# A change to a kernel

A Trainium2 kernel in raw Bass. Each change is traced through the code before it is run; then its result is given, and at the end why.

## The inputs

From the reference program:

~~~python
D_MODEL = 1024
BATCH = 1
SEQ = 1024
DEPTH = 1
N_BRANCHES = 4
BRANCH_WIDTH = D_MODEL // 4
RMS_EPS = 1e-6
CONV_WIDTH = 4
GLA_HEADS = 4
GLA_DV = BRANCH_WIDTH // GLA_HEADS
GLA_DK = GLA_DV // 2
GLA_RANK = 16
GLA_GATE_NORM = 16.0
GLA_CHUNK = 64
GLA_QK_W = GLA_HEADS * GLA_DK
GLA_V_W = GLA_HEADS * GLA_DV
LRU_WIDTH = BRANCH_WIDTH
LRU_BLOCKS = 4
LRU_C = 8.0
DIFF_HEADS = 4
DIFF_DV = BRANCH_WIDTH // DIFF_HEADS
DIFF_DH = DIFF_DV // 2
DIFF_QK_W = DIFF_HEADS * 2 * DIFF_DH
DIFF_V_W = DIFF_HEADS * DIFF_DV
Q_BLOCK = 128
GDN_HEADS = 4
GDN_DK = BRANCH_WIDTH // GDN_HEADS
GDN_DV = BRANCH_WIDTH // GDN_HEADS
GDN_CHUNK = 64
GDN_QK_W = GDN_HEADS * GDN_DK
GDN_V_W = GDN_HEADS * GDN_DV
IN_SPLITS = (GLA_QK_W, GLA_QK_W, GLA_V_W, GLA_V_W, 2 * GLA_RANK,
             LRU_WIDTH, LRU_WIDTH,
             DIFF_QK_W, DIFF_QK_W, DIFF_V_W,
             2 * GDN_QK_W + GDN_V_W, GDN_V_W, 4 * GDN_HEADS)
D_IN = sum(IN_SPLITS)
MEM_LEN = 256
XATTN_HEADS = 4
TOP_K = 2
~~~

The reference program's inputs, by name, type and shape:

~~~text
x: float32 [1, 1024, 1024]
mem: float32 [1, 256, 1024]
mix_norm: float32 [1, 1024]
w_in: float32 [1, 1024, 3120]
gla_lr_up: float32 [1, 2, 16, 128]
gla_lr_bias: float32 [1, 2, 128]
gla_norm: float32 [1, 64]
lru_conv_w: float32 [1, 4, 256]
lru_conv_b: float32 [1, 256]
lru_w_a: float32 [1, 2, 4, 64, 64]
lru_b_a: float32 [1, 2, 256]
lru_w_x: float32 [1, 2, 4, 64, 64]
lru_b_x: float32 [1, 2, 256]
lru_lambda: float32 [1, 2, 256]
diff_lq1: float32 [1, 32]
diff_lk1: float32 [1, 32]
diff_lq2: float32 [1, 32]
diff_lk2: float32 [1, 32]
diff_norm: float32 [1, 64]
gdn_conv_w: float32 [1, 4, 768]
gdn_a_log: float32 [1, 2, 4]
gdn_dt_bias: float32 [1, 2, 4]
gdn_norm: float32 [1, 64]
merge_w: float32 [1, 4, 1024, 1024]
merge_b: float32 [1, 4, 1024]
branch_up: float32 [1, 4, 256, 1024]
mix_out: float32 [1, 1024, 1024]
xattn_norm: float32 [1, 1024]
mem_norm: float32 [1, 1024]
xattn_wq: float32 [1, 1024, 1024]
xattn_wkv: float32 [1, 1024, 2048]
xattn_wo: float32 [1, 1024, 1024]
moe_norm: float32 [1, 1024]
moe_w_group: float32 [1, 1024, 4]
moe_b_group: float32 [1, 4]
moe_w_expert: float32 [1, 1024, 32]
moe_b_expert: float32 [1, 32]
moe_w1: float32 [1, 32, 1024, 512]
moe_w3: float32 [1, 32, 1024, 512]
moe_w2: float32 [1, 32, 512, 1024]
final_norm: float32 [1024]
~~~

## The kernel

This version passes the check below. Parts that the changes do not touch are left out, as marked.

~~~python
import math
from contextlib import ExitStack
import concourse.bass as bass
from concourse import mybir
P = 128
T = 1024
D = 1024
KT = D // P
TT = T // P
NH = 4
WS = 256.0
GSCALE = 1 / 16
NLAND = 4
PSCALE = 16.0
# ... lines 15 to 51 left out
    def mark(self, *key):
        self.n += 1
        assert key not in self.found, (self.name, key)
        self.found[key] = self.n
        return self.sem, 1
    def at(self, *key):
        if self.known is None:
            return self.sem, 1
        return self.sem, self.known[self.name][key]
    def last(self):
        return self.sem, self.n
def plan_panels(A):
# ... lines 64 to 72 left out
    def tm(name):
# ... lines 74 to 112 left out
def plan_schedule(panels):
    order = []
    at = [0]
# ... lines 116 to 144 left out
        for step in between:
# ... lines 146 to 172 left out
        more = u + 1 < NH * TT
# ... lines 174 to 178 left out
    gdn = [("fin", "diff")] + [None] * 10 + [("fin_tr", "diff")] + [None] * 6
    gdn += [("gdn_conv", "nq"), ("gdn_scal",)] + [None] * 5 + [("gdn_silu", "nq")] + [None] * 3 + [("gdn_ss", "nq")] + [None] * 4
# ... lines 181 to 187 stand in the diff
    early = {at: [x for p in ps for x in inv(0, p)] for at, ps in early.items()}
    gdn += [("gdn_a", 0, 0), None]
# ... lines 190 to 199 stand in the diff
            if i in (0, 1) and part in (1, 3, 5):
                gdn += inv(1, 3 * i + part // 2)
            if part == 2 and i and i + 1 < TT:
                gdn += [("gdn_back", 1)] * (i == 2) + [("gdn_load", i + 1)]
    dense("nq", "nk", "nv", *merge(2), between=gdn)
    dense("nz", between=[("fin", "gdn")])
    order.extend([("fin_gate", "gdn"), ("fin_tr", "gdn")])
# ... lines 207 to 214 left out
    last = 2 * NH - 1
# ... lines 216 to 233 left out
def build(nc, A, out, known):
# ... lines 235 to 245 left out
    with ExitStack() as ctx:
        def sem(name):
            return ctx.enter_context(nc.semaphore(name))
        def counter(name):
            if name not in counters:
                counters[name] = Counter(sem(name), name, known)
            return counters[name]
        SB = ctx.enter_context(nc.sbuf_tensor("arena", [P, 52992], F32))
        PS = ctx.enter_context(nc.psum_tensor("psum", [P, 8, 512], F32))
        def f32(off, *shape):
            n = 1
            for s in shape:
                n *= s
            v = SB[:, off:off + n]
            if len(shape) == 2:
                v = v.rearrange("p (a b) -> p a b", b=shape[1])
            if len(shape) == 3:
                v = v.rearrange("p (a b c) -> p a b c", b=shape[1], c=shape[2])
            return v
        def f16(off, *shape):
            n = 1
            for s in shape:
                n *= s
            v = SB[:, off:off + n // 2].bitcast(F16)
            if len(shape) == 2:
                v = v.rearrange("p (a b) -> p a b", b=shape[1])
            if len(shape) == 3:
                v = v.rearrange("p (a b c) -> p a b c", b=shape[1], c=shape[2])
            return v
        at = [0]
        def take(n):
            at[0] += n
# ... lines 278 to 284 stand in the diff
        small = take(3840 - at[0])
        H = (f16(take(4096), KT, T), f16(take(4096), KT, T))
        H_OFF = at[0] - 8192
        MG_OFF = take(8192)
        merged = f32(MG_OFF, KT, T)
        YP_OFF = take(4096)
        Y = [(f16(YP_OFF + 2048 * s, 2, T), f16(YP_OFF + 2048 * s + 1024, 2, T)) for s in range(2)]
        LAND = [f32(take(512), 2, 256) for _ in range(NLAND)]
        W = [(f16(take(1280), 10, 256), f16(take(1280), 10, 256)) for _ in range(2)]
# ... lines 294 to 296 left out
        BR = take(0)
# ... lines 298 to 363 left out
        NQ = f32(BR, 2, T)
        NK = f32(BR + 2048, 2, T)
        NKT = f32(BR + 4096, TT, 256)
# ... lines 367 to 373 stand in the diff
        NLT = [[f32(o + 1024 * d, NH, P) for d in range(2)] for o in LQ_OFF]
        NQT = [[f32(o + 1024 * d + 512, NH, P) for d in range(2)] for o in LQ_OFF]
        NX, NY, NZ_ = ([f32(UN + 2048 + 1536 * d + 512 * j, NH, P) for d in range(2)] for j in range(3))
        NKE, NKD, NWK, NQD, NVN = ([f32(UN + 5120 + 1280 * d + 256 * j, 2, P) for d in range(2)] for j in range(5))
# ... lines 378 to 390 left out
        n_beta = scol(64)
        n_la = scol(64)
        n_t = [scol(64) for _ in range(4)]
        n_eg = scol(192)
# ... lines 395 to 400 stand in the diff
        CD = n_cd.rearrange("p (d c t) -> p d c t", d=2, c=TT)
        FIN = {
            "gla": dict(o=GO, gate=GOGT, tmp=GTMP, row=R_GLAN, scale=1.0, times=1.0, y=1),
            "diff": dict(o=DO, gate=None, tmp=DTMP, row=R_DIFFN, scale=0.8 / PSCALE, times=PSCALE, y=0),
            "gdn": dict(o=NO, gate=NZT, tmp=NTMP, row=R_GDNN, scale=1.0, times=1.0, y=1),
# ... lines 406 to 423 left out
        SLOT = f32(o + 480, 2, TT)
# ... lines 425 to 453 left out
        def bc(ap, *shape):
            return ap.broadcast_to(list(shape))
        def heads(ap):
            return bc(ap.unsqueeze(2), P, NH, 64)
        def over(ap, n=NH):
            return bc(ap.unsqueeze(1), P, n, P)
# ... lines 460 to 565 left out
        def _(pe):
            for step in schedule:
                what = step[0]
                if what == "mm":
# ... lines 570 to 573 left out
                    bank = PS[:, n % 2, :]
# ... lines 575 to 586 left out
                    of = len(items) if kind[0] == "up" else len(items) // 4
# ... lines 588 to 653 left out
                elif what == "gla_s":
# ... lines 655 to 657 left out
                    cs = slice(c * P, c * P + P)
# ... lines 659 to 674 left out
                elif what == "gla_o":
# ... lines 676 to 678 left out
                    cs = slice(c * P, c * P + P)
                    bank = PS[:, 4 + i % 2, 0:256]
# ... lines 681 to 700 left out
                elif what == "diff_qk":
                    u = step[1]
                    h, qt = divmod(u, TT)
# ... lines 704 to 728 left out
                elif what == "diff_pv":
                    u = step[1]
                    h, qt = divmod(u, TT)
# ... lines 732 to 749 left out
                elif what == "gdn_tm":
# ... lines 751 to 753 left out
                    if s != "nq":
                        pe.wait_ge(*(v.at("norm", "nk") if s == "nk" else a.at("silu", "nv")))
                        for j in range(4):
                            pe.wait_ge(*(a.at("ln", "nk", j) if s == "nk" else a.at("tm", "nk", j)))
# ... lines 758 to 762 left out
                            tr.then_inc(*q.mark("tm", s, j))
# ... lines 764 to 771 left out
                elif what == "gdn_a":
# ... lines 773 to 775 left out
                    for d in range(2):
                        c = i if d == 0 else TT - 1 - i
                        cs = slice(c * P, c * P + P)
                        B0, B1, B2 = (PS[:, 2 + 3 * d + b, :].rearrange("p (h n) -> p h n", h=NH) for b in range(3))
                        if part == 0:
                            if i == 0 and d == 0:
                                pe.wait_ge(*counter("act_gdnp").at("tm", "nv", 3))
                                pe.wait_ge(*counter("act_gdnp").at("eg"))
                            pe.wait_ge(*po.at("tla", i, d))
                            if i:
                                pe.wait_ge(*a.at("dt", i - 1, d))
# ... lines 787 to 807 stand in the diff
                elif what == "gdn_c":
                    i, part = step[1:]
                    s = i % 2
                    q, v, a, po = (counter(f"{e}_gdn") for e in ("pe", "vec", "act", "pool"))
                    for d in range(2):
                        c = i if d == 0 else TT - 1 - i
                        B0, B1, B2 = (PS[:, 2 + 3 * d + b, :].rearrange("p (h n) -> p h n", h=NH) for b in range(3))
                        if part == 0:
# ... lines 816 to 818 left out
                            else:
                                pe.wait_ge(*v.at("qt", TT - 1, d))
                                pe.wait_ge(*a.at("diag", TT - 1, 0, 3))
                            pe.wait_ge(*po.at("lab", i, d))
                            for t in range(2):
                                mm = nc.tensor.matmul(B1[:, t, :], NWK[d][:, t, :], inc_b if d else inc_f, start=True, stop=True)
                            mm.then_inc(*q.mark("gbc", i, d))
                        if part in (0, 2):
                            if part == 0:
                                pe.wait_ge(*po.at("z", i, d))
# ... lines 829 to 839 stand in the diff
                                    mm = nc.tensor.matmul(B1[:, h, :], NZ_[d][:, h, :], NY[d][:, h, :], start=True, stop=True)
                                mm.then_inc(*q.mark("xy", i, d, lv))
# ... lines 842 to 860 stand in the diff
                                pe.wait_ge(*v.at("state", i - 1, d))
                            else:
# ... lines 863 to 867 left out
                        elif part == 6:
# ... lines 869 to 873 left out
                            pe.wait_ge(*v.at("qd", i, d))
                            for t in range(2):
# ... lines 876 to 882 stand in the diff
                elif what == "xattn_s":
                    g = step[1]
# ... lines 885 to 999 left out
        def _(sp):
            for step in schedule:
# ... lines 1002 to 1019 left out
                elif step[0] == "diff_stack":
# ... lines 1021 to 1027 left out
                    for m in range(2):
                        rows_of = slice(64 * (h % 2) + 32 * m, 64 * (h % 2) + 32 * m + 32)
                        for j in range(4):
                            to = slice(32 * j, 32 * j + 32)
# ... lines 1032 to 1079 left out
        def _(act):
            S = nc.scalar
            for step in schedule:
# ... lines 1083 to 1092 left out
                elif what == "evac":
# ... lines 1094 to 1097 left out
                    bank = PS[:, n % 2, :]
# ... lines 1099 to 1302 left out
                elif what == "fin_tr":
# ... lines 1304 to 1308 left out
                    for ft in range(2):
                        act.wait_ge(*counter("pe_fin").at("tr", br, ft))
                        S.activation(Y[slot][0][:, ft, :], PS[:, 2 + 2 * ft:4 + 2 * ft, :].rearrange("p a b -> p (a b)"),
                                     ACT.Copy).then_inc(*a.mark("yhi", br, ft))
# ... lines 1313 to 1328 left out
                elif what == "diff_tr":
# ... lines 1330 to 1334 left out
                    S.activation(DAT[u % 2][0][:, 4 * r:4 * r + 4, :], PS[:, 6 + r, :].rearrange("p (k n) -> p k n", k=4), ACT.Copy,
                                 scale=PSCALE).then_inc(*a.mark("at", u, r))
                elif what == "diff_pv":
                    u = step[1]
                    h, qt = divmod(u, TT)
# ... lines 1340 to 1354 left out
                elif what == "gdn_ss":
                    s = step[1]
                    a, v, q = counter("act_gdnp"), counter("vec_gdnp"), counter("pe_gdn")
                    if s != "nv":
# ... lines 1359 to 1365 left out
                        S.activation(NSQ, NSQ, ACT.Exp, scale=-0.5, bias=lneighth if s == "nq" else 0.0).then_inc(*a.mark("rn", s))
                elif what == "gdn_tm":
                    s = step[1]
                    a, v, q = counter("act_gdnp"), counter("vec_gdnp"), counter("pe_gdn")
                    if s != "nq":
                        for j in range(4):
                            act.wait_ge(*q.at("tm", s, j))
                            S.activation((NKT if s == "nk" else NVT)[:, 2 * j:2 * j + 2, :],
                                         PS[:, 2 + j, :].rearrange("p (c n) -> p c n", c=2), ACT.Copy).then_inc(*a.mark("tm", s, j))
                elif what == "gdn_scal":
# ... lines 1376 to 1378 left out
                    for d in range(2):
                        S.activation(BETA[:, d], ba[:, 0, d], ACT.Sigmoid).then_inc(*a.mark("beta", d))
                    act.wait_ge(*v.at("nabs"))
                    S.activation(n_t[1], n_t[1], ACT.Exp).then_inc(*a.mark("e"))
                    S.activation(n_al, rows[:, R_ALOG:R_ALOG + 8], ACT.Exp).then_inc(*a.mark("al"))
                elif what == "gdn_gam":
                    a, v = counter("act_gdnp"), counter("vec_gdnp")
                    act.wait_ge(*counter("pe_gdn").at("gam"))
                    S.activation(n_eg, PS[:, 6, 0:192], ACT.Exp).then_inc(*a.mark("eg"))
                elif what == "gdn_a":
# ... lines 1389 to 1397 left out
                    elif part == 2:
                        for d in range(2):
                            act.wait_ge(*(v.at("lt", i, 1) if d else q.at("l0", i)))
                            for b in range(4):
                                bp = slice(32 * b, 32 * b + 32)
                                src = NLT[i % 2][1][bp] if d else PS[bp, 3, :].rearrange("p (h n) -> p h n", h=NH)
                                S.activation(GDIAG[i // 4][bp, 8 * (i % 4) + 4 * d:8 * (i % 4) + 4 * d + 4, :], src[:, :, bp], ACT.Copy)                                    .then_inc(*a.mark("diag", i, d, b))
                elif what == "gdn_c":
                    i, part = step[1:]
                    a, v, q = (counter(f"{e}_gdn") for e in ("act", "vec", "pe"))
                    for d in range(2):
                        c = i if d == 0 else TT - 1 - i
                        if part == 0:
                            act.wait_ge(*q.at("gbc", i, d))
                            if i < 2:
# ... lines 1413 to 1418 stand in the diff
                                .then_inc(*a.mark("wk", i, d))
                        elif part == 6 and i < 4:
                            act.wait_ge(*q.at("o", i, d))
                            S.activation(NO[:, c, :], PS[:, 2 + 3 * d, 0:256], ACT.Copy).then_inc(*a.mark("o", i, d))
                elif what == "gdn_out":
                    i = step[1]
                    act.wait_ge(*counter("vec_gdn").at("qt", i, 1))
                    S.dma_start(A["gdn_lq"][i], LQ[i % 2]).then_inc(lq_out[i % 2], 16)
                elif what == "gdn_ship":
                    b = step[1]
                    act.wait_ge(*counter("act_gdn").at("diag", 4 * b + 3, 1, 3))
                    S.dma_start(A["gdn_diag"][b].rearrange("u (p c) -> p u c", c=32), GDIAG[b]).then_inc(diag_out[b], 16)
                elif what == "gdn_read":
# ... lines 1432 to 1438 stand in the diff
                    act.wait_ge(*counter("vec_gdn").at("inv", b))
                    for n, m in enumerate((NU[b], NUT[b])):
                        S.dma_start(A["gdn_inv"][b, n].rearrange("u (b f) -> (u b) f", b=4), m.rearrange("p r c -> p (r c)")).then_inc(inv_out[b], 16)
                elif what == "gdn_load":
                    i = step[1]
                    s = i % 2
                    q = counter("pe_gdn")
                    act.wait_ge(lq_out[s], 16 * TT // 2)
# ... lines 1447 to 1454 stand in the diff
                    for n in range(2):
                        S.dma_start(XZC[s][:, 8 * n:8 * n + 8, :],
                                    A["gdn_inv"][i // 4, n, 8 * (i % 4):8 * (i % 4) + 8].rearrange("u (p c) -> p u c", c=32)).then_inc(lq_in[s], 16)
                elif what == "x_again":
                    act.wait_ge(*counter("pe_fin").at("tr", "gdn", 1))
# ... lines 1460 to 1462 left out
                elif what == "merged_pair":
                    a = counter("act_pair")
                    for k in [step[1]]:
                        act.wait_ge(*counter("pool_merge").at(g_of["up", 3, k, 1]))
                        S.activation(MP[0][:, k, :], merged[:, k, :], ACT.Copy, scale=0.5 / WS).then_inc(*a.mark("merged", k))
# ... lines 1468 to 1471 left out
                elif what == "xattn_s":
                    g = step[1]
                    a, v, q = (counter(f"{e}_xattn") for e in ("act", "vec", "pe"))
                    for j in range(4):
# ... lines 1476 to 1478 left out
                        S.activation(XP[g % 2][:, j, :], PS[:, 2 + j // 2, (j % 2) * 256:(j % 2) * 256 + 256], ACT.Exp,
                                     scale=1 / 16, bias=x_mx[g % 2][:, j:j + 1], accum_out=x_l[g % 2][:, j:j + 1])\
                            .then_inc(*a.mark("p", g, j))
                elif what == "xattn_t":
                    g = step[1]
                    a, v, q = (counter(f"{e}_xattn") for e in ("act", "vec", "pe"))
                    for m in range(2):
# ... lines 1486 to 1488 left out
                        S.activation(XPT[g % 2][0][:, m, :], PS[:, 4 + m, :], ACT.Copy).then_inc(*a.mark("pt", g, m))
# ... lines 1490 to 1505 left out
            def silu(e):
                act.wait_ge(pe_a1, e + 1)
                after(act, vec_g, e)
                S.activation(SL, PS[:, 2, :], ACT.Silu, scale=1 / WS).then_inc(act_sl, 1)
            def x_copy(e, s):
                for half in range(2):
                    act.wait_ge(pe_xt, 2 * e + 1 + half)
                    S.activation(XT[s][0][:, 4 * half:4 * half + 4, :], PS[:, half, :].rearrange("p (k n) -> p k n", k=4),
                                 ACT.Copy).then_inc(act_xt, 1)
            def y_copy(e, s, n):
                after(act, y_out[s], 16 * n)
                for half in range(2):
                    act.wait_ge(pe_y, 2 * e + 1 + half)
                    S.activation(YB[s][:, half, :], PS[:, 5 + half, :], ACT.Copy, scale=1 / (WS * GSCALE)).then_inc(act_y, 1)
                act.wait_ge(act_y, 2 * e + 2)
                S.dma_start(YROWS[bass.ds(e * P, P), :], YB[s].rearrange("p a b -> p (a b)")).then_inc(y_out[s], 16)
            def g_copy(e):
                act.wait_ge(pe_gt, e + 1)
                S.activation(GUT[0], PS[:, 4, :].rearrange("p (k n) -> p k n", k=KE), ACT.Copy).then_inc(act_gt, 1)
# ... lines 1525 to 1560 left out
        def _(dve):
# ... lines 1562 to 1581 left out
            for step in schedule:
# ... lines 1583 to 1591 left out
                elif what == "evac":
# ... lines 1593 to 1596 left out
                    bank = PS[:, n % 2, :]
# ... lines 1598 to 1731 left out
                elif what == "gla_scan":
# ... lines 1733 to 1738 left out
                    for c in range(TT):
                        cs = slice(c * P, c * P + P)
# ... lines 1741 to 1753 left out
                elif what == "gla_mul":
# ... lines 1755 to 1761 left out
                    V.scalar_tensor_tensor(QT_, GQK[:, 0, :], 32 ** -0.5, TB, ALU.mult, ALU.mult).then_inc(*v.mark("qt", d))
                    for h in range(NH):
                        hp = slice(32 * h, 32 * h + 32)
# ... lines 1765 to 1811 left out
                        V.scalar_tensor_tensor(o3, o3, f["scale"], bc(gain.unsqueeze(1), P, 32, 64), ALU.mult, ALU.mult)\
# ... lines 1813 to 1843 left out
                elif what == "diff_qk":
                    u = step[1]
                    h, qt = divmod(u, TT)
# ... lines 1847 to 1908 left out
                elif what == "gdn_scal":
# ... lines 1910 to 1915 left out
                    for d in range(2):
                        V.tensor_tensor(t3[0][:, d], ba[:, 1, d], bc(dtb[:, d].unsqueeze(1), P, TT, NH), ALU.add).then_inc(*v.mark("a", d))
                    dve.wait_ge(*v.last())
                    V.tensor_scalar(n_t[2], n_t[0], -1.0, None, ALU.mult).then_inc(*v.mark("neg"))
                    dve.wait_ge(*v.last())
                    V.tensor_tensor(n_t[1], n_t[0], n_t[2], ALU.min).then_inc(*v.mark("nabs"))
                    dve.wait_ge(*a.at("e"))
                    log1p(n_t[1], n_t[2], n_t[3], n_la, v, "log1p")
                    V.scalar_tensor_tensor(n_t[0], n_t[0], 0.0, n_la, ALU.max, ALU.add).then_inc(*v.mark("sp"))
                    dve.wait_ge(*v.last())
                    dve.wait_ge(*a.at("al"))
                    for d in range(2):
                        V.scalar_tensor_tensor(LAd[:, d], t3[0][:, d], -1.0, bc(al[:, d].unsqueeze(1), P, TT, NH), ALU.mult, ALU.mult)\
                            .then_inc(*v.mark(*(("la",) if d else ("la0",))))
# ... lines 1930 to 1935 stand in the diff
                                      n_eg[hp, 128:192].rearrange("p (a t u) -> p a t u", t=2, u=2)[:, :, :, par])\
                            .then_inc(*v.mark("cd", par))
                elif what == "gdn_a":
# ... lines 1939 to 1941 left out
                    for d in range(2):
                        c = i if d == 0 else TT - 1 - i
                        B1, B2 = (PS[:, 3 + 3 * d + b, :].rearrange("p (h n) -> p h n", h=NH) for b in range(2))
                        if part == 1:
# ... lines 1946 to 1958 stand in the diff
                    U, UT = NU[b], NUT[b]
                    if first_row == 1:
                        dve.wait_ge(diag_in[b], 16)
                    for j in range(first_row, next_row):
                        n = 31 - j
                        part = n_tmp[:, 0:n * j].rearrange("p (r c) -> p r c", c=j)
                        V.tensor_tensor(part, bc(U[:, j + 1:32, j:j + 1], P, n, j), bc(U[:, j:j + 1, 0:j], P, n, j), ALU.mult)\
                            .then_inc(*v.mark("term", b, j))
                        dve.wait_ge(*v.last())
                        V.tensor_tensor(U[:, j + 1:32, 0:j], U[:, j + 1:32, 0:j], part, ALU.subtract).then_inc(*v.mark("row", b, j))
                        dve.wait_ge(*v.last())
                    if next_row == 31:
# ... lines 1971 to 1974 left out
                        for m in (U, UT):
                            V.memset(m.rearrange("p r c -> p (r c)")[:, ::33], 1.0).then_inc(*v.mark(*(("inv", b) if m is UT else ("one", b))))
                elif what == "gdn_c":
                    i, part = step[1:]
                    v, a, q, po = (counter(f"{e}_gdn") for e in ("vec", "act", "pe", "pool"))
# ... lines 1980 to 1995 stand in the diff
                        elif part == 5:
                            dve.wait_ge(*q.at("v", i, d))
                            V.tensor_tensor(NVN[d].rearrange("p t (u n) -> p (t u) n", u=2),
                                            PS[:, 3 + 3 * d, 0:256].rearrange("p (h n) -> p h n", h=NH), heads(BETA[:, d, c, :]),
                                            ALU.mult).then_inc(*v.mark("vn", i, d))
                        elif part == 6:
                            dve.wait_ge(*q.at("u", i, d))
                            V.tensor_tensor(NKE[d], PS[:, 4 + 3 * d, 0:256].rearrange("p (t n) -> p t n", t=2), over(bd64, 2), ALU.mult)\
# ... lines 2004 to 2030 left out
                elif what == "xattn_n":
                    g = step[1]
                    v, a, q = (counter(f"{e}_xattn") for e in ("vec", "act", "pe"))
                    for j in range(2):
# ... lines 2035 to 2037 left out
                        V.tensor_tensor(XP[g % 2][:, 2 * j:2 * j + 2, :], XP[g % 2][:, 2 * j:2 * j + 2, :],
                                        bc(x_l[g % 2][:, 2 * j:2 * j + 2].unsqueeze(2), P, 2, 256), ALU.mult).then_inc(*v.mark("pn", g, j))
# ... lines 2040 to 2066 left out
                then(V.tensor_tensor(dst, w, bc(r_wm.unsqueeze(2), P, TT, n), ALU.is_equal), key, "one")
# ... lines 2068 to 2091 left out
            then(V.tensor_tensor(r_a, r_o1, r_o2, ALU.add), "both")
# ... lines 2093 to 2110 left out
            then(V.scalar_tensor_tensor(r_pos, bc(K_E.unsqueeze(1), P, TT, NE), float(P), r_pos, ALU.mult, ALU.add), "slots")
# ... lines 2112 to 2114 left out
            slots = SLOT.rearrange("p k t -> p (k t)")
# ... lines 2116 to 2133 left out
            then(V.tensor_tensor(r_gs, r_gs, r_gm, ALU.mult), "sums")
# ... lines 2135 to 2199 left out
        def _(pool):
# ... lines 2201 to 2219 left out
            G.memset(nmask, 0.0).then_inc(*c.mark("nm0"))
# ... lines 2221 to 2230 left out
            pool.wait_ge(*c.last())
            for b in range(4):
# ... lines 2233 to 2241 stand in the diff
                    select(part, part, [[-2 * B, n], [0, B]], 0 if d else -B, 1, ALU.is_ge, 0.0, ("nm", d, lv, 1))
                    pool.wait_ge(*c.last())
                    select(part, part, [[2 * B, n], [0, B]], B - 1 if d else 2 * B - 1, -1, ALU.is_ge, 0.0, ("nm", d, lv, 2))
            for step in schedule:
                what = step[0]
                if what == "evac":
# ... lines 2248 to 2250 left out
                    if kind[0] == "up" and kind[1] != 1:
                        dst = merged[:, kind[2], kind[3] * 512:kind[3] * 512 + 512]
                        pool.wait_ge(*counter("vec_evac").at(n))
                        G.tensor_tensor(dst, dst, SG[2 + (gate_no[n] - 1) % 2], ALU.add).then_inc(*counter("pool_merge").mark(n))
                elif what == "lru_dir":
                    d, t = step[1:]
                    po = counter("pool_lru")
                    if d + t == 0:
                        pool.wait_ge(*c.at("zero_row"))
                        G.dma_start(YROWS[NE * P:, :].rearrange("(b p) d -> p b d", p=P),
                                    bc(ZERO_ROW.unsqueeze(1), P, NOV, D)).then_inc(spare_rows, 16)
# ... lines 2262 to 2279 left out
                elif what == "mm" and kind_of[gid[step[1], step[2]]] == ("nq", 0, 0) and step[3] == 0:
                    po = counter("pool_gdnp")
                    pool.wait_ge(*counter("pe_diff").at("tr", NH * TT - 1, 1))
                    pool.wait_ge(*counter("vec_diff").at("max", NH * TT - 1, 1))
                    G.memset(RAW[0][:, :, 0:2], 0.0).then_inc(*po.mark("pad0"))
# ... lines 2285 to 2311 stand in the diff
                    po, v, q, a = (counter(f"{e}_gdn") for e in ("pool", "vec", "pe", "act"))
                    if part == 0:
                        for d in range(2):
                            c_ = i if d == 0 else TT - 1 - i
                            if i == 0 and d == 0:
                                pool.wait_ge(*counter("vec_gdnp").at("cd", 1))
# ... lines 2318 to 2324 stand in the diff
                            pool.wait_ge(*a.at("dt", i, d))
                            after(pool, lq_out[s], 16 * (i // 2))
                            G.tensor_tensor(NQT[s][d], NY[d], over(inc_b if d else inc_f), ALU.mult).then_inc(*po.mark("dts", i, d))
                elif what == "gdn_c":
# ... lines 2329 to 2331 left out
                    def spread(dst, of, d):
# ... lines 2333 to 2335 left out
                    if part == 0:
                        for d in range(2):
# ... lines 2338 to 2340 left out
                            spread(NX[d], d, d).then_inc(*po.mark("x", i, d))
                            spread(NZ_[d], 1 - d, d).then_inc(*po.mark("z", i, d))
                            if i == 0:
                                pool.wait_ge(diag_out[1], 16)
                            c_ = i if d == 0 else TT - 1 - i
                            G.tensor_copy(NWK[d].rearrange("p t (u n) -> p (t u) n", u=2), heads(LAd[:, d, c_, :]))\
                                .then_inc(*po.mark("lab", i, d))
                    elif part == 1:
                        for d in range(2):
                            c_ = i if d == 0 else TT - 1 - i
# ... lines 2351 to 2357 left out
                elif what == "norm_stats" and step[1] == "x2":
                    po = counter("pool_route")
                    pool.wait_ge(*counter("pool_merge").at(g_of["up", 3, KT - 1, 1]))
# ... lines 2361 to 2439 left out
~~~

## The check

Each version is built for the chip and then run in the instruction-level simulator with its race detector on. The run must end, and the outputs must be finite and agree with the reference within bounds. A version can fail by a data race, a semaphore race, a deadlock, NaN or inf, wrong values, a read of memory that it has not written, or a refusal by the build. The simulator fills memory that was never written with NaN and refuses most reads of bytes that still belong to an earlier tile. The race detector takes semaphore waits and drains, with what follows from them, as order. Queue order serves between TensorE's matmuls and transposes, except in the row-tile case below; on another engine it does not order a compute instruction's write after an earlier compute instruction's read, whatever the distance. It also counts as data races, when nothing orders them, two engines on one PSUM bank and 32-partition quadrant, reads included; two matmuls from different row tiles of one tiling mode into one bank and quadrant; and two Pool instructions in which different Q7 cores both read or both write the same 16 partitions, the cores being counted from each operand's start partition. A wait on an engine's compute instruction covers its earlier compute instructions. Most reads of SBUF or PSUM bytes last written under another tensor's name are refused, padding included.

## Change 1, to the kernel above

~~~diff
--- before.py
+++ after.py
@@ -181,7 +181,7 @@
     gdn += [("gdn_norm", "nq"), ("gdn_gam",)] + [None] * 4
     gdn += [("gdn_conv", "nk")] + [None] * 5 + [("gdn_silu", "nk")] + [None] * 3 + [("gdn_ss", "nk")] + [None] * 4
     gdn += [("gdn_norm", "nk")] + [None] * 2 + [("gdn_tm", "nk")] + [None] * 2
-    gdn += [("gdn_conv", "nv")] + [None] * 5 + [("gdn_silu", "nv")] + [None] * 3 + [("gdn_tm", "nv"), ("gdn_kb", 0)]
+    gdn += [("gdn_conv", "nv")] + [None] * 5 + [("gdn_silu", "nv")] + [None] * 3 + [("gdn_tm", "nv")]
     steps_of = ([(j, min(j + 3, 31)) for j in range(1, 31, 3)], [(j, j + 5) for j in range(1, 31, 5)])
     inv = lambda b, p: [("gdn_inv", b, *steps_of[b][p])]
     early = {(4, 1): (0,), (4, 2): (1, 2), (5, 0): (3,), (5, 1): (4,), (5, 2): (5,), (6, 0): (6,), (6, 1): (7,), (6, 2): (8, 9)}
@@ -190,10 +190,10 @@
     for i in range(TT):
         gdn += [("gdn_a", i, 1)] + early.get((i, 0), []) + [None]
         if i + 1 < TT:
-            gdn += [("gdn_a", i + 1, 0), ("gdn_kb", i + 1)]
-        gdn += early.get((i, 1), []) + [("gdn_a", i, 2), None] + early.get((i, 2), [])
+            gdn += [("gdn_a", i + 1, 0)]
+        gdn += early.get((i, 1), []) + [("gdn_a", i, 2)] + [("gdn_load", 0)] * (i == 7) + [None] + early.get((i, 2), [])
         gdn += [("gdn_out", i)] + [("gdn_ship", 0)] * (i == 3) + [("gdn_back", 0)] * (i == 6) + [None] + [("gdn_read", 0)] * (i == 3)
-    gdn += [("gdn_ship", 1), ("gdn_load", 0), ("gdn_load", 1), None, ("gdn_read", 1), None]
+    gdn += [("gdn_ship", 1), ("gdn_load", 1), ("gdn_read", 1)]
     for i in range(TT):
         for part in range(7):
             gdn += [("gdn_c", i, part)] + [None] * (1, 1, 1, 1, 1, 1, 0)[part]
@@ -278,7 +278,7 @@
             return at[0] - n
         ident, inc_f, inc_b, st_f, st_b, ones, bd64 = (f32(take(P), P) for _ in range(7))
         gla_bd = f32(take(256), 256)
-        nmask = f16(take(2 * P), 4, P)
+        nmask = f16(take(P), 2, P)
         blk_of = f32(take(4), 4)
         cols = f32(take(NCOLS), NCOLS)
         rows = f32(take(NROWS), NROWS)
@@ -367,7 +367,7 @@
         NVT = f32(BR + 6144, TT, 256)
         NO = f32(BR + 8192, TT, 256)
         NS = [f32(BR + 10240 + 256 * d, 2, P) for d in range(2)]
-        NKB = [f32(BR + 10752 + 512 * d, NH, P) for d in range(2)]
+        OFF = ((slice(64, P), slice(0, 64)), (slice(0, 64), slice(64, P)))
         UN = BR + 11776
         LQ_OFF = (UN, YP_OFF + 2048)
         LQ = [f32(o, 2048) for o in LQ_OFF]
@@ -395,6 +395,10 @@
         n_cd = scol(32)
         n_al = scol(8)
         n_tmp = scol(240)
+        SLOT_OF = (0, 2, 1, 3)
+        n_las, n_bes = n_t[2], n_t[3]
+        LAS = n_las.rearrange("p (d c h) -> p d c h", d=2, c=TT)
+        BES = n_bes.rearrange("p (d c h) -> p d c h", d=2, c=TT)
         BETA = n_beta.rearrange("p (d c h) -> p d c h", d=2, c=TT)
         LAd = n_la.rearrange("p (d c h) -> p d c h", d=2, c=TT)
         EG = n_eg.rearrange("p (k d c h) -> p k d c h", k=3, d=2, c=TT)
@@ -787,21 +791,19 @@
                             nc.tensor.matmul(B0[:, :, :], st_f if d else st_b, NX[d], start=True, stop=True)\
                                 .then_inc(*q.mark("seg", i, d))
                         elif part == 1:
-                            pe.wait_ge(*po.at("kb", i, d, 1, 1))
                             if i:
-                                pe.wait_ge(*v.at("lt", i - 1, d))
+                                pe.wait_ge(*v.at("qt", i - 1, d))
                                 if d == 0:
                                     pe.wait_ge(*a.at("diag", i - 1, 0, 3))
-                            for h in range(NH):
-                                mm = nc.tensor.matmul(B1[:, h, :], NKB[d][:, h, :], NK[:, h // 2, cs], start=True, stop=True)
-                            mm.then_inc(*q.mark("kk", i, d))
-                            if i:
-                                pe.wait_ge(*v.at("qt", i - 1, d))
-                            for h in range(NH):
-                                mm = nc.tensor.matmul(B2[:, h, :], NKB[d][:, h, :], NQ[:, h // 2, cs], start=True, stop=True)
-                            mm.then_inc(*q.mark("qk", i, d))
+                            for t in range(4):
+                                for u, bank in enumerate((B1, B2)):
+                                    hp = slice(64 * u, 64 * u + 64)
+                                    mm = nc.tensor.matmul(bank[:, t, :], NK[hp, t % 2, cs], (NK if t < 2 else NQ)[hp, t % 2, cs],
+                                                          start=True, stop=True)
+                                    if t == 3:
+                                        mm.then_inc(*q.mark("qk", i, d, u))
                         elif d == 0:
-                            pe.wait_ge(*v.at("lt", i, 0))
+                            pe.wait_ge(*v.at("qt", i, 0))
                             for h in range(NH):
                                 tr = nc.tensor.transpose(B1[:, h, :], NLT[s][0][:, h, :], ident)
                             tr.then_inc(*q.mark("l0", i))
@@ -829,11 +831,13 @@
                             else:
                                 pe.wait_ge(*v.at("z", i, d, 5))
                             for h in range(NH):
-                                mm = nc.tensor.matmul(B0[:, h, :], NLT[s][d][:, h, :], NX[d][:, h, :], start=True, stop=True)
+                                rows_y, cols_y = (slice(None), slice(None)) if part == 0 else OFF[d]
+                                mm = nc.tensor.matmul(B0[rows_y, h, cols_y], NLT[s][d][cols_y, h, rows_y], NX[d][cols_y, h, cols_y],
+                                                      start=True, stop=True)
                             mm.then_inc(*q.mark("y", i, d, 5 + part // 2))
                         elif part in (1, 3):
                             lv = 5 + part // 2
-                            pe.wait_ge(*v.at("yn", i, d, lv))
+                            pe.wait_ge(*(v if lv == 5 else a).at("yn", i, d, lv))
                             if lv == 5:
                                 pe.wait_ge(*a.at("qd", i, d))
                                 for h in range(NH):
@@ -842,19 +846,21 @@
                                 if i:
                                     pe.wait_ge(*v.at("um", i - 1, d))
                             for h in range(NH):
-                                mm = nc.tensor.matmul(B2[:, h, :], NY[d][:, h, :], NZ_[d][:, h, :], start=True, stop=True)
+                                rows_y, cols_y = (slice(None), slice(None)) if lv == 5 else OFF[d]
+                                mm = nc.tensor.matmul(B2[cols_y, h, rows_y], NY[d][rows_y, h, cols_y], NZ_[d][rows_y, h, rows_y],
+                                                      start=True, stop=True)
                             mm.then_inc(*q.mark("zy", i, d, lv))
                         elif part == 4:
-                            pe.wait_ge(*v.at("z", i, d, 6))
+                            pe.wait_ge(*a.at("z", i, d, 6))
                             pe.wait_ge(*po.at("kd", i, d))
                             for h in range(NH):
                                 mm = nc.tensor.matmul(PS[64 * (h % 2):64 * (h % 2) + 64, 2 + 3 * d, (h // 2) * P:(h // 2) * P + P],
-                                                      NKE[d][:, h // 2, (h % 2) * 64:(h % 2) * 64 + 64], NZ_[d][:, h, :],
+                                                      NKE[d][:, h // 2, (h % 2) * 64:(h % 2) * 64 + 64], NZ_[d][:, SLOT_OF[h], :],
                                                       start=True, stop=True)
                             mm.then_inc(*q.mark("wk", i, d))
                         elif part == 5:
                             for h in range(NH):
-                                nc.tensor.matmul(PS[:, 3 + 3 * d, h * 64:h * 64 + 64], NZ_[d][:, h, :],
+                                nc.tensor.matmul(PS[:, 3 + 3 * d, h * 64:h * 64 + 64], NZ_[d][:, SLOT_OF[h], :],
                                                  NVT[:, c, h * 64:h * 64 + 64], start=h == 0, stop=False)
                             pe.wait_ge(*a.at("wk", i, d))
                             if i:
@@ -876,7 +882,7 @@
                                 nc.tensor.matmul(PS[:, 2 + 3 * d, t * P:t * P + P], NQD[d][:, t, :], NS[d][:, t, :],
                                                  start=t == 0, stop=False)
                             for h in range(NH):
-                                mm = nc.tensor.matmul(PS[:, 2 + 3 * d, h * 64:h * 64 + 64], NQT[s][d][:, h, :],
+                                mm = nc.tensor.matmul(PS[:, 2 + 3 * d, h * 64:h * 64 + 64], NQT[s][d][:, SLOT_OF[h], :],
                                                       NVN[d].rearrange("p t n -> p (t n)")[:, h * 64:h * 64 + 64],
                                                       start=False, stop=h == NH - 1)
                             mm.then_inc(*q.mark("o", i, d))
@@ -1413,6 +1419,16 @@
                                 act.wait_ge(diag_out[1], 16)
                             S.activation(NQD[d], PS[:, 3 + 3 * d, 0:256].rearrange("p (t n) -> p t n", t=2), ACT.Exp)\
                                 .then_inc(*a.mark("qd", i, d))
+                        elif part in (2, 3):
+                            rows_y, cols_y = OFF[d]
+                            if part == 2:
+                                act.wait_ge(*q.at("y", i, d, 6))
+                                S.activation(NY[d][rows_y, :, cols_y], PS[rows_y, 2 + 3 * d, :].rearrange("p (h n) -> p h n", h=NH)[:, :, cols_y],
+                                             ACT.Copy, scale=-1.0).then_inc(*a.mark("yn", i, d, 6))
+                            else:
+                                act.wait_ge(*q.at("zy", i, d, 6))
+                                S.activation(NZ_[d][cols_y, :, rows_y], PS[cols_y, 4 + 3 * d, :].rearrange("p (h n) -> p h n", h=NH)[:, :, rows_y],
+                                             ACT.Copy).then_inc(*a.mark("z", i, d, 6))
                         elif part == 4:
                             act.wait_ge(*q.at("wk", i, d))
                             S.activation(NWK[d], PS[:, 2 + 3 * d, 0:256].rearrange("p (t n) -> p t n", t=2), ACT.Copy, scale=-1.0)\
@@ -1432,7 +1448,8 @@
                     b = step[1]
                     act.wait_ge(diag_out[b], 16)
                     if b:
-                        act.wait_ge(*counter("pe_gdn").at("qk", TT - 1, 1))
+                        for u in range(2):
+                            act.wait_ge(*counter("pe_gdn").at("qk", TT - 1, 1, u))
                     S.dma_start(NU[b].rearrange("p r c -> p (r c)"), A["gdn_diag"][b].rearrange("u (b f) -> (u b) f", b=4)).then_inc(diag_in[b], 16)
                 elif what == "gdn_back":
                     b = step[1]
@@ -1447,8 +1464,7 @@
                     act.wait_ge(inv_out[i // 4], 32)
                     if i < 2:
                         act.wait_ge(*q.at("l0", TT - 2 + i))
-                        act.wait_ge(*q.at("qk", TT - 1, 1))
-                        act.wait_ge(*counter("act_gdn").at("diag", TT - 1, 1, 3))
+                        act.wait_ge(*counter("act_gdn").at("diag", TT - 2 + i, 1, 3))
                     else:
                         act.wait_ge(*q.at("o", i - 2, 1))
                     S.dma_start(LQ[s], A["gdn_lq"][i]).then_inc(lq_in[s], 16)
@@ -1930,6 +1946,11 @@
                 elif what == "gdn_gam":
                     v, a = counter("vec_gdnp"), counter("act_gdnp")
                     dve.wait_ge(*a.at("eg"))
+                    for by_slot, by_head in ((n_las, n_la), (n_bes, n_beta)):
+                        for u in range(2):
+                            V.tensor_copy(by_slot.rearrange("p (a u t) -> p a u t", u=2, t=2)[:, :, u, :],
+                                          by_head.rearrange("p (a t u) -> p a t u", t=2, u=2)[:, :, :, u])\
+                                .then_inc(*v.mark("slots", by_slot is n_bes, u))
                     for par in range(2):
                         hp = slice(64 * par, 64 * par + 64)
                         V.tensor_copy(n_cd[hp, :].rearrange("p (a t) -> p a t", t=2),
@@ -1946,13 +1967,15 @@
                             dve.wait_ge(*po.at("dts", i, d))
                             if i >= 2:
                                 dve.wait_ge(*(a.at("diag", i - 2, 1, 3) if d else q.at("l0", i - 2)))
-                            V.tensor_tensor(NLT[s][d], NQT[s][d], bc(BETA[:, d, c, :].unsqueeze(2), P, NH, P), ALU.mult)\
+                            V.tensor_tensor(NLT[s][d], NQT[s][d], bc(BES[:, d, c, :].unsqueeze(2), P, NH, P), ALU.mult)\
                                 .then_inc(*v.mark("dt1", i, d))
                             dve.wait_ge(*v.last())
-                            dve.wait_ge(*q.at("kk", i, d))
-                            V.tensor_tensor(NLT[s][d], B1[:, :, :], NLT[s][d], ALU.mult).then_inc(*v.mark("lt", i, d))
-                            dve.wait_ge(*q.at("qk", i, d))
-                            V.tensor_tensor(NQT[s][d], B2[:, :, :], NQT[s][d], ALU.mult).then_inc(*v.mark("qt", i, d))
+                            BB = PS[:, 3 + 3 * d:5 + 3 * d, :]
+                            for u in range(2):
+                                dve.wait_ge(*q.at("qk", i, d, u))
+                            for n, (of, to) in enumerate((("lt", NLT), ("qt", NQT))):
+                                both = to[s][d].rearrange("p (u t) n -> p u (t n)", u=2)
+                                V.tensor_tensor(both, BB[:, :, 256 * n:256 * n + 256], both, ALU.mult).then_inc(*v.mark(of, i, d))
                 elif what == "gdn_inv":
                     b, first_row, next_row = step[1:]
                     v = counter("vec_gdn")
@@ -1980,16 +2003,13 @@
                     for d in range(2):
                         c = i if d == 0 else TT - 1 - i
                         B0, B1, B2 = (PS[:, 2 + 3 * d + b, :].rearrange("p (h n) -> p h n", h=NH) for b in range(3))
-                        if part in (0, 2):
-                            lv = 5 + part // 2
-                            dve.wait_ge(*q.at("y", i, d, lv))
-                            V.tensor_tensor(NY[d], B0[:, :, :], over(nmask[:, 2 * d + lv - 5, :]), ALU.mult).then_inc(*v.mark("yn", i, d, lv))
-                        elif part in (1, 3):
-                            lv = 5 + part // 2
-                            dve.wait_ge(*q.at("zy", i, d, lv))
-                            if lv == 5:
-                                V.tensor_tensor(NX[d], B1[:, :, :], NX[d], ALU.add).then_inc(*v.mark("x", i, d, lv))
-                            V.tensor_tensor(NZ_[d], B2[:, :, :], NZ_[d], ALU.add).then_inc(*v.mark("z", i, d, lv))
+                        if part == 0:
+                            dve.wait_ge(*q.at("y", i, d, 5))
+                            V.tensor_tensor(NY[d], B0[:, :, :], over(nmask[:, d, :]), ALU.mult).then_inc(*v.mark("yn", i, d, 5))
+                        elif part == 1:
+                            dve.wait_ge(*q.at("zy", i, d, 5))
+                            V.tensor_tensor(NX[d], B1[:, :, :], NX[d], ALU.add).then_inc(*v.mark("x", i, d, 5))
+                            V.tensor_tensor(NZ_[d], B2[:, :, :], NZ_[d], ALU.add).then_inc(*v.mark("z", i, d, 5))
                         elif part == 4:
                             dve.wait_ge(*a.at("qd", i, d))
                             V.tensor_tensor(NQD[d], NQD[d], NQ[:, :, c * P:c * P + P], ALU.mult).then_inc(*v.mark("qd", i, d))
@@ -2233,9 +2253,9 @@
                 G.memset(blk_of[32 * b:32 * b + 32, b:b + 1], 1.0).then_inc(*c.mark("blk", b))
                 pool.wait_ge(*c.last())
             for d in range(2):
-                for lv in (5, 6):
+                for lv in (5,):
                     B = 2 ** lv
-                    part = nmask[:, 2 * d + lv - 5, :].rearrange("p (n s b) -> p n s b", s=2, b=B)[:, :, d, :]
+                    part = nmask[:, d, :].rearrange("p (n s b) -> p n s b", s=2, b=B)[:, :, d, :]
                     G.memset(part, -1.0).then_inc(*c.mark("nm", d, lv, 0))
                     pool.wait_ge(*c.last())
                     n = P // (2 * B)
@@ -2285,27 +2305,7 @@
                     G.memset(RAW[0][:, :, 2 + T:4 + T], 0.0).then_inc(*po.mark("pad"))
                     for d in range(2):
                         G.memset(NS[d], 0.0).then_inc(*po.mark(*(("s0",) if d else ("s00",))))
-                        G.memset(NKB[d], 0.0).then_inc(*po.mark("kb0", d))
                     pool.wait_ge(*po.last())
-                elif what == "gdn_kb":
-                    i = step[1]
-                    po, q = counter("pool_gdn"), counter("pe_gdn")
-                    for d in range(2):
-                        c_ = i if d == 0 else TT - 1 - i
-                        cs = slice(c_ * P, c_ * P + P)
-                        if i == 0:
-                            pool.wait_ge(*counter("act_gdnp").at("tm", "nv", 3))
-                        else:
-                            pool.wait_ge(*q.at("qk", i - 1, d))
-                        for t in range(2):
-                            for u in range(2):
-                                if po.n:
-                                    pool.wait_ge(*po.last())
-                                if counter("pool_merge").n:
-                                    pool.wait_ge(*counter("pool_merge").last())
-                                hp = slice(64 * u, 64 * u + 64)
-                                G.tensor_copy(NKB[d][hp, 2 * t + u, :], NK[hp, t, cs]).then_inc(*po.mark("kb", i, d, t, u))
-                                pool.wait_ge(*po.last())
                 elif what == "gdn_a":
                     i, part = step[1:]
                     s = i % 2
@@ -2318,7 +2318,7 @@
                                 pool.wait_ge(*counter("act_gdnp").at("tm", "nv", 3))
                             if i:
                                 pool.wait_ge(*q.at("seg", i - 1, d))
-                            G.tensor_tensor(NX[d], over(inc_b if d else inc_f), bc(LAd[:, d, c_, :].unsqueeze(2), P, NH, P), ALU.mult)\
+                            G.tensor_tensor(NX[d], over(inc_b if d else inc_f), bc(LAS[:, d, c_, :].unsqueeze(2), P, NH, P), ALU.mult)\
                                 .then_inc(*po.mark("tla", i, d))
                     elif part == 1:
                         for d in range(2):
~~~

### Trace

1. Hunks in order.
- Schedule: `gdn_kb` steps go; `("gdn_load", 0)` moves to just after `("gdn_a", 7, 2)`; two `None` go.
- `nmask` shrinks to `[P, 2, P]`; `NKB` goes; `OFF`, `SLOT_OF`, `LAS` (`n_t[2]`) and `BES` (`n_t[3]`) are new.
- PE `gdn_a` part 1: K=64 matmuls from `NK[hp]` into `B1` (u=0) and `B2` (u=1), marks `qk,i,d,u`; part 2 waits on `qt`.
- PE `gdn_c` parts 2, 3: 64×64 matmuls into part of `B0` and `B2`; `yn` and `z` of level 6 come from ScalarE; `SLOT_OF` indexes `NZ_` and `NQT`.
- ScalarE: two new evacuations of banks `2+3d` and `4+3d`; waits of `gdn_read` and `gdn_load` change.
- VectorE: slot copies in `gdn_gam`; `BB` reads; level 6 removed.
- Pool: mask level 6, the `NKB` memset and `gdn_kb` removed; `LAS` read.

2. Slot layout. Bank u, column block t: t=0,1 hold K·K of head `2t+u`, t=2,3 hold K·Q. `both` places (u, t) at slot `2u+t`, so slots hold heads 0, 2, 1, 3. `SLOT_OF = (0, 2, 1, 3)` maps head 1 to slot 2 and head 2 to slot 1, which agrees. The copies write `by_slot[a, u, t] = by_head[a, t, u]`, the same mapping. `NWK` in `lab` keeps `LAd` in head order, as its `(t u)` view requires.

3. Row tiles in `gdn_a` part 1. u=0 reads partitions 0–63 and writes bank `3+3d`; u=1 reads 64–127 and writes bank `4+3d`. For d=0 these are banks 3 and 4, for d=1 banks 6 and 7. Each row tile has its own bank on every trip, so the pair cannot collide. Each `start=True` matmul overwrites its own column block and nothing accumulates.

4. Reuse of those banks. PE waits `qt, i-1, d`, the later of the two VectorE reads of `BB`, which covers `lt`. For d=0 it also waits `diag, i-1, 0, 3`, ScalarE's read of bank 3. The transpose into bank 3 waits `qt, i, 0`, which follows both `qk, i, 0, u` marks. VectorE waits both marks before reading. Closed.

5. Who writes `LAS` and `BES` first? The four copies precede the `cd` copies on VectorE, and Pool waits `cd, 1` before `tla`, which covers them. `dt1` waits Pool's `dts`, downstream of the same wait. Sources: `la` is written in `gdn_scal`; the copies follow `eg`, behind PE's `gam`, whose waits are left out. The same holds for `n_beta`. `n_t[2]`, `n_t[3]` were last used by `log1p`, and `dve.wait_ge(*v.last())` after `sp` orders those uses.

6. Waits lost with `gdn_kb`. PE's `kb` wait carried `tm, nv, 3`; PE holds that wait itself at i=0, part 0. `NK` is final after `norm, nk`, waited in `gdn_tm`. Pool's `po.last()` waits separated consecutive Pool instructions; `tla` and `dts` start every operand at partition 0, so each core touches only its own 16 partitions. `NX` reuse keeps `seg, i-1, d`.

7. The moved `gdn_load 0` overwrites `LQ[0]`. It waits `lq_out[0] >= 64`: `gdn_out` 0, 2, 4, 6 are all issued earlier, 4×16 = 64. `gdn_back 0` is issued at i=6, so `inv_out[0] >= 32` can be met. `l0, 6` and `diag, 6, 1, 3` exist by then. No cycle. Readers of `NLT[0]`, `NQT[0]` are covered by those three waits. The dropped `qk, 7, 1` wait protected `NKB`; the offset of `XZC` is left out.

8. `gdn_c` part 2, `B0` = bank `2+3d`. d=0: `rows_y` = 64–127, `cols_y` = 0–63. `lhsT` and `rhs` sit on partitions 0–63 (row tile 0) and the output on 64–127 of bank 2. d=1: operands on 64–127, output on partitions 0–63 of bank 5. Shapes are K=64, M=64, N=64, with operand starts equal. All four heads share a row tile. The previous PE write of the bank is part 0's full-array matmul, read by `yn, 5`, which PE waited on in part 1. Closed.

9. Part 3, `B2` = bank `4+3d`. d=0: operands on 64–127, output partitions 0–63 of bank 4, columns 64–127 per head. d=1: operands on 0–63, output 64–127 of bank 7. The previous reader `z, i, d, 5` was waited in part 2. ScalarE's `yn, 6` overwrites one block of `NY`; PE read `NY` in part 1, before `y, 6` on the same queue, which ScalarE waits on.

10. Values. For d=0 the old level-6 mask kept rows 64–127 and columns of half 0 (lower select `-128n - 64 + p >= 0`, memset on `s = d`), times −1, matching `OFF[0]` and `scale=-1.0`. `NX` is block-diagonal at 64 after level 5, so contracting over `cols_y` alone loses only zeros. The old `NZ += B2` added into a zero off-diagonal block, so the copy is equivalent. Part 3 reads only the rewritten block of `NY`, never the stale level-5 blocks.

11. Two engines on one bank. ScalarE reads bank 2 partitions 64–127 after `y, 6`; the next PE write of bank 2 is part 4, after `a z, 6`, later on ScalarE than `yn, 6`. ScalarE reads bank 4 at `z, 6`; the next write is part 6's `u`, after PE's wait on it. Part 4's matmuls have K=128. VectorE touches banks `3+3d`, `4+3d` only in parts 1, 5, 6, each behind PE marks downstream of ScalarE's read. ScalarE's `qd` read of bank 3 is waited in part 1.

12. `NZ_` across engines. ScalarE writes block `[cols_y, rows_y]` after `zy, 6`, behind PE's wait on `z, 5`, so VectorE's full write is ordered first. Part 3 reads the disjoint block `[rows_y, rows_y]` and precedes the mark anyway. Pool's next `spread` waits in lines left out; a wait on a mark that no longer exists would fail the lookup, and `kk` and vector `yn/z, 6` have no printed user remaining.

13. Row tiles across phases. Bank 4 takes row tile 64 in both phases; bank 7 takes row tile 64 in `gdn_a` and row tile 0 in `gdn_c`, with `qt, 7, 1` waited between at i=0 and a different tile size. Ordered.

14. `gdn_load 1` overwrites `LQ[1]`: `lq_out[1] >= 64` needs `gdn_out 7`, issued before; `l0, 7` and `diag, 7, 1, 3` close the rest. `gdn_read 1` waits both `qk, 7, 1, u`.

15. Weighing. No printed line shows a fault. The riskiest new access is the early `XZC[0]` write in `gdn_load 0`, whose offset is unprinted; its `LQ[0]` half is closed by `act.wait_ge(lq_out[s], 16 * TT // 2)` with the `l0` and `diag` waits. The alternating row tiles are closed by `enumerate((B1, B2))`. The forecast is a pass.

Verdict before the run: it passes the check (chance of passing: 66 in 100).

### Result

The version passed the check. It also gave the right result on a Trainium2 chip.

## Why change 1 passed

A near version failed with a data race:

~~~text
PsumBankConflict: PSUM bank conflict (core 0): PE WRITE(psum) and the earlier PE WRITE(psum) both use PSUM bank 3, partitions 0-31, and nothing orders them: the earlier instruction is PE instruction #4041 and engine PE is only synchronized with PE instructions through #4032. PSUM collision: two Tensor Engine matmuls from different row tiles (stationary operands at SBUF partitions 0 and 64, tiling mode 64x128) write the same PSUM bank quadrant (partitions 0-127 and 0-127) without ordering. The PE array runs different row tiles of one tiling mode concurrently; on trn2 this is NRT error 1004 (PSUM_COLLISION) at 4 or more fp32 columns per matmul and silently wrong sums at 1-2 columns.
[cut]
~~~

From that version to this one (the hunks that bear on the fault; 5 others are left out):

~~~diff
--- before.py
+++ after.py
@@ -396,4 +396,8 @@
         n_al = scol(8)
         n_tmp = scol(240)
+        SLOT_OF = (0, 2, 1, 3)
+        n_las, n_bes = n_t[2], n_t[3]
+        LAS = n_las.rearrange("p (d c h) -> p d c h", d=2, c=TT)
+        BES = n_bes.rearrange("p (d c h) -> p d c h", d=2, c=TT)
         BETA = n_beta.rearrange("p (d c h) -> p d c h", d=2, c=TT)
         LAd = n_la.rearrange("p (d c h) -> p d c h", d=2, c=TT)
@@ -789,19 +793,16 @@
                         elif part == 1:
                             if i:
-                                pe.wait_ge(*v.at("lt", i - 1, d))
+                                pe.wait_ge(*v.at("qt", i - 1, d))
                                 if d == 0:
                                     pe.wait_ge(*a.at("diag", i - 1, 0, 3))
-                            for h in range(NH):
-                                hp = slice(64 * (h % 2), 64 * (h % 2) + 64)
-                                mm = nc.tensor.matmul(B1[:, h, :], NK[hp, h // 2, cs], NK[hp, h // 2, cs], start=True, stop=True)
-                            mm.then_inc(*q.mark("kk", i, d))
-                            if i:
-                                pe.wait_ge(*v.at("qt", i - 1, d))
-                            for h in range(NH):
-                                hp = slice(64 * (h % 2), 64 * (h % 2) + 64)
-                                mm = nc.tensor.matmul(B2[:, h, :], NK[hp, h // 2, cs], NQ[hp, h // 2, cs], start=True, stop=True)
-                            mm.then_inc(*q.mark("qk", i, d))
+                            for t in range(4):
+                                for u, bank in enumerate((B1, B2)):
+                                    hp = slice(64 * u, 64 * u + 64)
+                                    mm = nc.tensor.matmul(bank[:, t, :], NK[hp, t % 2, cs], (NK if t < 2 else NQ)[hp, t % 2, cs],
+                                                          start=True, stop=True)
+                                    if t == 3:
+                                        mm.then_inc(*q.mark("qk", i, d, u))
                         elif d == 0:
-                            pe.wait_ge(*v.at("lt", i, 0))
+                            pe.wait_ge(*v.at("qt", i, 0))
                             for h in range(NH):
                                 tr = nc.tensor.transpose(B1[:, h, :], NLT[s][0][:, h, :], ident)
@@ -1961,11 +1968,13 @@
                             if i >= 2:
                                 dve.wait_ge(*(a.at("diag", i - 2, 1, 3) if d else q.at("l0", i - 2)))
-                            V.tensor_tensor(NLT[s][d], NQT[s][d], bc(BETA[:, d, c, :].unsqueeze(2), P, NH, P), ALU.mult)\
+                            V.tensor_tensor(NLT[s][d], NQT[s][d], bc(BES[:, d, c, :].unsqueeze(2), P, NH, P), ALU.mult)\
                                 .then_inc(*v.mark("dt1", i, d))
                             dve.wait_ge(*v.last())
-                            dve.wait_ge(*q.at("kk", i, d))
-                            V.tensor_tensor(NLT[s][d], B1[:, :, :], NLT[s][d], ALU.mult).then_inc(*v.mark("lt", i, d))
-                            dve.wait_ge(*q.at("qk", i, d))
-                            V.tensor_tensor(NQT[s][d], B2[:, :, :], NQT[s][d], ALU.mult).then_inc(*v.mark("qt", i, d))
+                            BB = PS[:, 3 + 3 * d:5 + 3 * d, :]
+                            for u in range(2):
+                                dve.wait_ge(*q.at("qk", i, d, u))
+                            for n, (of, to) in enumerate((("lt", NLT), ("qt", NQT))):
+                                both = to[s][d].rearrange("p (u t) n -> p u (t n)", u=2)
+                                V.tensor_tensor(both, BB[:, :, 256 * n:256 * n + 256], both, ALU.mult).then_inc(*v.mark(of, i, d))
                 elif what == "gdn_inv":
                     b, first_row, next_row = step[1:]
~~~

The weak place was `gdn_a` part 1 on TensorE. The original kernel used the zero-padded `NKB[d][:, h, :]` on all 128 partitions, so each bank saw one row tile. The change reads `NK[hp, ...]` directly with K=64, from partition 0 or 64, which makes two row tiles.

The rule is in the message and in the Trainium skill, PSUM — Partial Sum Buffer: different row tiles of one tiling mode run concurrently and must not write one bank and quadrant unordered. Queue order does not separate them.

The near version wrote `B1[:, h, :]` with `hp` set by `h % 2` and no wait inside the loop. For d=0, `B1` is bank 2+0+1 = 3, matching "PSUM bank 3", "partitions 0 and 64" and "64x128". The pair is likely heads 0 and 1 of `kk`. At 128 columns the message gives error 1004; no chip run of that version is shown.

`for u, bank in enumerate((B1, B2))` with `hp = slice(64 * u, 64 * u + 64)` ties each row tile to one bank: 3 and 4 for d=0, 6 and 7 for d=1. Both banks now hold both products, so VectorE waits on both `qk, i, d, u` marks and PE waits on `qt`. Heads land in order 0, 2, 1, 3, which `SLOT_OF`, `LAS` and `BES` follow.

The trace in hindsight. Step 3 decided it: each row tile has its own bank, the very point on which the near version failed. 

Step 7's "protected `NKB`" is a guess, and `XZC`'s offset is unprinted. ScalarE's wait on `lt, 7, 1` in `gdn_a` part 2 already covers `qk, 7, 1` before `gdn_load 0`. Steps 5 (`gam`, `log1p`), 10 (`spread`), 11 (`u`), 12 (Pool's waits) and 13 (the branch at i=0) rested on left-out lines. Step 6 omitted the lost wait on `pool_merge`. The pass settles these doubts for the checker, and the chip run gave right values. Step 15 ranked `XZC` riskiest, while the near run failed on the row tiles.

To carry over. When a change replaces zero-padded 128-partition matmul operands with slices starting at partitions 0 and 64, list each matmul's start partition and PSUM bank, and check that unordered row tiles never share a bank and quadrant. If the outputs are regrouped for this, follow the new head order through every later reader and per-head scalar.
